# A change to a kernel

A Trainium2 kernel in Tile. Each change is traced through the code before it is run; then its result is given, and at the end why.

## The reference

~~~python
import math
import jax, jax.numpy as jnp
from jax import lax
import numpy as np
D_MODEL = 1024
BATCH = 1
SEQ = 2048
DEPTH = 1
D_MIX = D_MODEL
CONV_CH = D_MIX // 2
CONV_GROUPS = 8
CONV_WIDTH = 31
SB_HEADS = 8
SB_HEAD_DIM = 64
SB_WIDTH = SB_HEADS * SB_HEAD_DIM
Q_BLOCK = 128
D_FF = int(math.ceil((8 * D_MODEL / 3) / 256) * 256)
IN_COLS = 2 * CONV_CH + 3 * SB_WIDTH
EPS = 1e-6
kernel_name = "hymba_conformer_stickbreaking_sandwich"
def _rmsnorm(x, g):
    xf = x.astype(jnp.float32)
    y = xf * lax.rsqrt(jnp.mean(xf * xf, axis=-1, keepdims=True) + EPS)
    return (y * g.astype(jnp.float32)).astype(x.dtype)
def _layernorm(x, g, b):
    xf = x.astype(jnp.float32)
    mu = jnp.mean(xf, axis=-1, keepdims=True)
    var = jnp.mean(jnp.square(xf - mu), axis=-1, keepdims=True)
    y = (xf - mu) * lax.rsqrt(var + EPS)
    return (y * g.astype(jnp.float32) + b.astype(jnp.float32)).astype(x.dtype)
def _conformer_conv(val, gate, conv_w, conv_b, ln_g, ln_b):
    glu = val * jax.nn.sigmoid(gate)
    padded = jnp.pad(glu, ((0, 0), (CONV_WIDTH - 1, 0), (0, 0)))
    y = lax.conv_general_dilated(
        padded, conv_w.astype(glu.dtype), window_strides=(1,), padding="VALID",
        dimension_numbers=("NWC", "WIO", "NWC"), feature_group_count=CONV_CH)
    y = y + conv_b
    y = _layernorm(y, ln_g, ln_b)
    return jax.nn.silu(y)
def _stick_breaking(q, k, v):
    B, S = q.shape[0], q.shape[1]
    scale = 1.0 / math.sqrt(SB_HEAD_DIM)
    qh = jnp.transpose(q, (0, 2, 1, 3))
    kh = jnp.transpose(k, (0, 2, 1, 3))
    vh = jnp.transpose(v, (0, 2, 1, 3))
    nb = S // Q_BLOCK
    q_blocks = jnp.transpose(qh.reshape(B, SB_HEADS, nb, Q_BLOCK, SB_HEAD_DIM), (2, 0, 1, 3, 4))
    starts = jnp.arange(nb, dtype=jnp.int32) * Q_BLOCK
    key_pos = jnp.arange(S, dtype=jnp.int32)
    def one_block(args):
        qb, t0 = args
        z = jnp.einsum("bhqd,bhkd->bhqk", qb, kh,
                       preferred_element_type=jnp.float32) * scale
        q_pos = t0 + jnp.arange(Q_BLOCK, dtype=jnp.int32)
        mask = key_pos[None, :] < q_pos[:, None]
        log_beta = jax.nn.log_sigmoid(z)
        log_1m_beta = jnp.where(mask, jax.nn.log_sigmoid(-z), 0.0)
        between = lax.cumsum(log_1m_beta, axis=3, reverse=True) - log_1m_beta
        attn = jnp.where(mask, jnp.exp(log_beta + between), 0.0)
        return jnp.einsum("bhqk,bhkd->bhqd", attn.astype(vh.dtype), vh)
    out = lax.map(one_block, (q_blocks, starts))
    out = jnp.transpose(out, (1, 0, 3, 2, 4))
    return out.reshape(B, S, SB_HEADS, SB_HEAD_DIM)
def setup_inputs(seed: int = 0) -> dict:
    key = jax.random.key(seed)
    ks = jax.random.split(key, 16)
    nrm = jax.random.normal
    def gain(k, shape):
        return 1.0 + 0.05 * nrm(k, shape, jnp.float32)
    return {
        "x": nrm(ks[0], (BATCH, SEQ, D_MODEL), jnp.float32),
        "g_pre_mix": gain(ks[1], (DEPTH, D_MODEL)),
        "w_in": nrm(ks[2], (DEPTH, D_MODEL, IN_COLS), jnp.float32) * D_MODEL ** -0.5,
        "conv_w": nrm(ks[3], (DEPTH, CONV_WIDTH, 1, CONV_CH), jnp.float32) * CONV_WIDTH ** -0.5,
        "conv_b": 0.02 * nrm(ks[4], (DEPTH, CONV_CH), jnp.float32),
        "conv_ln_g": gain(ks[5], (DEPTH, CONV_CH)),
        "conv_ln_b": 0.02 * nrm(ks[6], (DEPTH, CONV_CH), jnp.float32),
        "attn_norm_g": gain(ks[7], (DEPTH, SB_HEADS, SB_HEAD_DIM)),
        "w_out": nrm(ks[8], (DEPTH, D_MIX, D_MODEL), jnp.float32) * D_MIX ** -0.5,
        "g_post_mix": gain(ks[9], (DEPTH, D_MODEL)),
        "g_pre_ffn": gain(ks[10], (DEPTH, D_MODEL)),
        "w_gate": nrm(ks[11], (DEPTH, D_MODEL, D_FF), jnp.float32) * D_MODEL ** -0.5,
        "w_up": nrm(ks[12], (DEPTH, D_MODEL, D_FF), jnp.float32) * D_MODEL ** -0.5,
        "w_down": nrm(ks[13], (DEPTH, D_FF, D_MODEL), jnp.float32) * D_FF ** -0.5,
        "g_post_ffn": gain(ks[14], (DEPTH, D_MODEL)),
    }
def reference(x, g_pre_mix, w_in, conv_w, conv_b, conv_ln_g, conv_ln_b, attn_norm_g,
              w_out, g_post_mix, g_pre_ffn, w_gate, w_up, w_down, g_post_ffn):
    B, S, _ = x.shape
    h = x
    for l in range(DEPTH):
        a = _rmsnorm(h, g_pre_mix[l])
        u = jnp.einsum("bsd,dc->bsc", a, w_in[l])
        c_val = u[..., :CONV_CH]
        c_gate = u[..., CONV_CH:2 * CONV_CH]
        qkv = u[..., 2 * CONV_CH:].reshape(B, S, 3, SB_HEADS, SB_HEAD_DIM)
        conv_out = _conformer_conv(c_val, c_gate, conv_w[l], conv_b[l], conv_ln_g[l], conv_ln_b[l])
        attn_out = _stick_breaking(qkv[:, :, 0], qkv[:, :, 1], qkv[:, :, 2])
        attn_out = _rmsnorm(attn_out, attn_norm_g[l]).reshape(B, S, SB_WIDTH)
        mixed = jnp.concatenate([conv_out, attn_out], axis=-1)
        y = jnp.einsum("bsc,cd->bsd", mixed, w_out[l])
        h = h + _rmsnorm(y, g_post_mix[l])
        f_in = _rmsnorm(h, g_pre_ffn[l])
        gt = jnp.einsum("bsd,df->bsf", f_in, w_gate[l])
        up = jnp.einsum("bsd,df->bsf", f_in, w_up[l])
        f = jnp.einsum("bsf,fd->bsd", jax.nn.silu(gt) * up, w_down[l])
        h = h + _rmsnorm(f, g_post_ffn[l])
    return h
_drawn_inputs = setup_inputs
def setup_inputs(seed=0):
    import zlib
    import numpy as np
    out = dict(_drawn_inputs(seed))
    spreads = {}
    factors = {'conv_b': 3.474, 'conv_ln_b': 6.38}
    for name, (base, spread) in spreads.items():
        noise = np.random.default_rng([zlib.crc32(name.encode()), seed]).standard_normal(out[name].shape)
        drawn = base * np.exp(spread * noise) if base else spread * noise
        out[name] = __import__('jax').numpy.asarray(drawn.astype(out[name].dtype))
    for name, factor in factors.items():
        out[name] = (out[name] * factor).astype(out[name].dtype)
    return out
~~~

## The kernel

This version passes the check below. Parts that the changes do not touch are left out, as marked.

~~~python
from contextlib import ExitStack
from itertools import cycle
import concourse.bass as bass
import concourse.tile as tile
from concourse import mybir
from concourse.masks import make_identity
from concourse._compat import with_exitstack
F32 = mybir.dt.float32
F32R = mybir.dt.float32r
BF16 = mybir.dt.bfloat16
AF = mybir.ActivationFunctionType
ALU = mybir.AluOpType
AX = mybir.AxisListType
PSUM = bass.MemoryType.PSUM
DRAM = bass.MemoryType.DRAM
P = 128
S = 2048
D = 1024
KT = D // P
CH = 512
CB = CH // P
# ... lines 22 to 24 left out
NF = FF // P
G = 512
NG = S // G
TT = G // P
# ... lines 29 to 63 left out
def at(line, pos):
# ... lines 65 to 72 left out
class Side:
# ... lines 74 to 80 left out
    def step(self):
        if self.over or (self.wait is not None and not self.wait()):
# ... lines 83 to 111 left out
def layer_kernel(ctx: ExitStack, tc: tile.TileContext, x, xT, g_pre_mix, w_in, conv_w, conv_b, ln_g, ln_b,
# ... lines 113 to 115 left out
    dp = ctx.enter_context(tc.tile_pool(name="scratch", bufs=1, space=DRAM))
    wp = ctx.enter_context(tc.tile_pool(name="weights", bufs=2))
    rp = ctx.enter_context(tc.tile_pool(name="rows", bufs=3))
# ... lines 119 to 128 left out
    def const(pool, name, src, shape):
        t = pool.tile(shape, F32, name=name)
        waiting.append((t, src))
# ... lines 132 to 137 left out
    def bank(name):
        return mm.tile([P, G], F32, tag="mm", name=name)
    def ev(name, dt=F32, n=G):
        return rp.tile([P, n], dt, tag="ev", name=name, bufs=4)
    def row(name):
        return rp.tile([P, D], F32, tag="row", name=name, bufs=4)
# ... lines 144 to 157 left out
    def load_w(w):
        src, n = w
        H = wp.tile([P, D], F32R, tag="wH", name="wH", bufs=3)
        L = wp.tile([P, D], F32R, tag="wL", name="wL", bufs=3)
        key = id(src), n
        raw = wp.tile([P, D], F32, tag="raw", name="raw")
        nc.sync.dma_start(raw, src[n])
        nc.scalar.activation(H, raw, AF.Copy)
        if key in kept:
# ... lines 167 to 169 left out
        kept[key] = dp.tile([P, D], F32, name=f"wL_{len(kept)}")
        nc.sync.dma_start(kept[key], L.bitcast(F32))
        return H, L
    def half_w(w):
        src, n = w
        r = wp.tile([P, D], F32, tag="raw", name="raw")
        H = wp.tile([P, D], F32R, tag="wH", name="wH", bufs=3)
        L = wp.tile([P, D], F32R, tag="wL", name="wL", bufs=3)
# ... lines 178 to 181 left out
    class Weights:
        def __init__(self, srcs, ahead=2, load=load_w):
# ... lines 184 to 188 left out
        def next(self):
            while len(self.tiles) < min(self.n + 1 + self.ahead, len(self.srcs)):
                self.tiles.append(self.load(self.srcs[len(self.tiles)]))
            self.n += 1
            return self.tiles[self.n - 1]
# ... lines 194 to 205 left out
    def to_col(rows, k, Hs, Ls, g, banks=bank):
        ps = banks("tps")
        for t in range(TT):
            nc.tensor.transpose(ps[:, t * P:(t + 1) * P], rows[t][:, k * P:(k + 1) * P], id32)
        H = Hs[k // 4][:, k % 4, :]
        nc.scalar.activation(H, ps, AF.Copy, scale=g[:, k:k + 1])
        nc.vector.scalar_tensor_tensor(Ls[k // 4][:, k % 4, :], ps, g[:, k:k + 1], H.bitcast(F32), ALU.mult,
                                       ALU.subtract)
    A = ExitStack()
# ... lines 215 to 217 left out
    xp = ctx.enter_context(tc.tile_pool(name="acts", bufs=1))
    C = ExitStack()
    fup = C.enter_context(tc.tile_pool(name="sums", bufs=1))
    vp = C.enter_context(tc.tile_pool(name="conv", bufs=1))
    ap = A.enter_context(tc.tile_pool(name="attn", bufs=2))
    pp = A.enter_context(tc.tile_pool(name="psum", bufs=2, space=PSUM))
# ... lines 224 to 297 left out
    def cols(rs, tiles, g, banks=bank):
# ... lines 299 to 301 left out
    def prep(g):
# ... lines 303 to 309 left out
        for k in range(KT):
            r = rows["x", g * TT + k // 2][:, k % 2, :]
            H = Hs[k // 4][:, k % 4, :]
# ... lines 313 to 316 left out
    def xtiles():
        Hs, Ls = [], []
        for hf in range(2):
            H = xp.tile([P, 4, G], F32R, tag="xH", name="xH", bufs=2)
            L = xp.tile([P, 4, G], F32R, tag="xL", name="xL", bufs=2)
# ... lines 322 to 325 left out
    def inproj(g, order):
# ... lines 327 to 332 left out
        for kind, c in order:
# ... lines 334 to 360 left out
            else:
                H = ev("qkH", F32R)
                L = ev("qkL", F32R)
# ... lines 364 to 378 left out
    def taps(g):
        acc = vp.tile([P, CB, G], F32, tag="acc", name="acc", bufs=1)
# ... lines 381 to 393 left out
        for _ in range(TAPLAG):
            yield 3
        yield from convnorm(g, acc)
    def convnorm(g, acc):
        for t in range(TT):
# ... lines 399 to 409 left out
            nc.vector.scalar_tensor_tensor(y, y, mv[:, 0:1], lng, ALU.subtract, ALU.mult)
            nc.vector.scalar_tensor_tensor(y, y, mv[:, 2:3], lnb, ALU.mult, ALU.add)
            s = vp.tile([P, CH], F32, tag="cs", name="cs", bufs=1)
            nc.scalar.activation(s, y, AF.Sigmoid)
            nc.gpsimd.tensor_tensor(s, y, s, ALU.mult)
            for _ in range(LAG):
                yield 3
            pt = pp.tile([P, G], F32, tag="cv", name="cps", bufs=1).rearrange("p (c t) -> p c t", c=CB)
            for c in range(CB):
                nc.tensor.transpose(pt[:, c, :], s[:, c * P:(c + 1) * P], id32)
            r = s.rearrange("p (c t) -> p c t", c=CB)
            nc.scalar.activation(r, pt, AF.Copy)
            nc.scalar.dma_start(conv[g][:, :, ts_], r)
        done.add(("conv", g))
    mc = {}
    def mix(g, tiles=None):
        yield need(("conv", g), ("attn", g))
        Hs, Ls = xtiles() if tiles is None else tiles()
        mc[g] = (Hs, Ls)
        for k in range(KT):
            if k < CB:
                m = ev("m")
                nc.sync.dma_start(m, conv[g][:, k, :])
            else:
                m = ma[g, k - CB]
            H = Hs[k // CB][:, k % CB, :]
            nc.scalar.activation(H, m, AF.Copy)
            nc.vector.tensor_tensor(Ls[k // CB][:, k % CB, :], m, H.bitcast(F32), ALU.subtract)
        done.add(("mix", g))
        yield 1
    ma = {}
    def attn(g):
# ... lines 442 to 450 left out
        def fetch(h, c):
# ... lines 452 to 455 left out
            return dict(h=h, c=c, K=K, V=V, A=[])
        def scores(u, j):
# ... lines 458 to 465 left out
            if diag:
                nc.vector.tensor_tensor(z[:, w - P:w], z[:, w - P:w], msk, ALU.add)
            om = ap.tile([P, G + 1], F32, tag="om", name="om", bufs=NOM)
            nc.gpsimd.tensor_copy(om[:, G:G + 1], hd_["prev"][j])
            nc.scalar.activation(om[:, G - w:G], z[:, 0:w], AF.Sigmoid, scale=-0.125)
            a = ap.tile([P, G], F32, tag="A", name="A", bufs=NA)
            nc.scalar.activation(a[:, 0:w], z[:, 0:w], AF.Sigmoid, scale=0.125)
            r = om[:, G - w:G + 1][:, ::-1]
            nc.vector.tensor_tensor_scan(r, r, z[:, 0:1].to_broadcast([P, w + 1]), one, ALU.mult, ALU.bypass)
            nc.gpsimd.tensor_tensor(a[:, 0:w], a[:, 0:w], om[:, G - w + 1:G + 1], ALU.mult)
# ... lines 476 to 478 left out
            u["A"].append(a)
            return w
        def values(u, b):
            hd_ = heads[u["h"]]
            diag = u["c"] == g
            if hd_["o"] is None:
# ... lines 485 to 487 left out
            pt = pp.tile([P, G], F32, tag="at", name="at")
            for j in range(q0 // P, TT):
                nc.tensor.transpose(pt[:, j * P:(j + 1) * P], u["A"][j][:, b * P:(b + 1) * P], id32)
# ... lines 491 to 498 left out
        def fold_halves(h):
# ... lines 500 to 505 left out
            pf = pp.tile([P, TT, 2, DH], F32, tag="at", name="pf")
            for j in range(TT):
                nc.tensor.transpose(pf[:, j, :, :].rearrange("p l d -> p (l d)"), oT[:, j * P:(j + 1) * P], id32)
            nc.vector.tensor_reduce(ot[:, :, h % 2, :], pf.rearrange("p t l d -> p t d l"), AX.X, ALU.add)
            if h % 2 == 1:
# ... lines 511 to 514 left out
                nc.vector.tensor_reduce(ss[:, 0, :], sq, AX.X, ALU.add)
                rstd_of(ss[:, 1, :], ss[:, 0, :], DH, "msa")
                nc.vector.tensor_tensor(o3, o3, ss[:, 1, :].unsqueeze(2).to_broadcast([P, 2 * TT, DH]), ALU.mult)
        def back(h):
            p = h // 2
            ot = pair[p]
            pt = pp.tile([P, G], F32, tag="at", name="po")
# ... lines 522 to 524 left out
            nc.scalar.activation(m, pt, AF.Copy, scale=ag[:, p:p + 1])
            ma[g, p] = m
        units = [(h, c) for h in range(NH) for c in range(g, -1, -1)]
        last = None
        later = []
        for n in range(len(units) + 1):
# ... lines 531 to 537 left out
            for i in range(TT):
                w = 0
                if u is not None:
                    w += scores(u, i)
                if last is not None:
                    w += values(last, i)
                later = [(k - 1, fn, a) for k, fn, a in later]
                while later and later[0][0] <= 0:
                    _, fn, a = later.pop(0)
                    if fn is back and g > 1:
                        yield need(("mix", g - 2))
                    fn(a)
                yield w
            if last is not None and last["c"] == 0:
                h = last["h"]
                oT = ap.tile([P, G], F32, tag="oT", name="oT", bufs=1)
                nc.scalar.activation(oT, heads[h]["o"], AF.Copy)
                heads[h]["oT"] = oT
                later.append((FOLD, fold_halves, h))
                if h % 2:
                    later.append((BACK, back, h))
            last = u
        for _, fn, a in later:
            if fn is back and g > 1:
                yield need(("mix", g - 2))
            fn(a)
        done.add(("attn", g))
    ys = {}
    def outproj(g, rows_, n=2):
        Hs, Ls = mc[g]
        wts = Weights([(w_out, n) for n in range(KT)])
        for e in range(2):
            es = slice(e * G, (e + 1) * G)
            for kp in range(0, CB, n):
                ws = [wts.next() for _ in range(n)]
                for t in range(TT):
                    us = slice(t * P, (t + 1) * P)
                    ps = bank("ops")
                    for i in range(2 * n):
                        k = 2 * kp + i
                        H, L = (h[k // CB][:, k % CB, us] for h in (Hs, Ls))
                        WH, WL = (m[:, i % 2 * G:(i % 2 + 1) * G] for m in ws[i // 2])
                        nc.tensor.matmul(ps, L, WH, start=i == 0, stop=False)
                        nc.tensor.matmul(ps, H, WH, start=False, stop=False)
                        nc.tensor.matmul(ps, H, WL, start=False, stop=i == 2 * n - 1)
                    if kp == 0:
                        nc.scalar.activation(rows_[t][:, es], ps, AF.Copy)
                    else:
                        nc.vector.tensor_tensor(rows_[t][:, es], ps, rows_[t][:, es], ALU.add)
# ... lines 587 to 589 left out
        done.add(("out", g))
    def big():
        t = [cm.tile([P, 2, D], F32, tag="big", name="big", bufs=2) for _ in range(2)]
        return [t[i // 2][:, i % 2, :] for i in range(TT)]
    gpo = []
    def residual(T, keep=False):
        for _ in residual_parts(T, keep):
            pass
    def residual_parts(T, keep):
        g, t = divmod(T, TT)
        if t == 0:
            gpo.append(gain(g_post_mix))
        y = ys[g][t]
        r, junk = row("xr"), row("junk")
# ... lines 604 to 607 left out
        nc.vector.scalar_tensor_tensor(y, y, rs, gpo[-1], ALU.mult, ALU.mult)
        for e in range(2):
            es = slice(e * G, (e + 1) * G)
            nc.gpsimd.tensor_tensor(y[:, es], y[:, es], r[:, es], ALU.add)
        nc.sync.dma_start(hd[T], y)
        rms_of(rstd2[:, T:T + 1], y, junk)
        done.add(("h", T))
        if keep:
            nc.scalar.activation(y, y, AF.Copy, scale=rstd2[:, T:T + 1])
            rows["h", T] = y
        yield
    HF = NF // 2
    add, sub, mult = ALU.add, ALU.subtract, ALU.mult
    W = (w_gate, w_up)
    def two(t):
        return t[:, 0:G], t[:, G:2 * G]
    def four(t):
        return [t[:, i, :] for i in range(4)]
    def f32(t):
        return t.bitcast(F32)
    def matmul(ps, a, b, **flags):
# ... lines 629 to 636 stand in the diff
        for k in range(KT):
            to_col([rows["h", g * TT + t] for t in range(TT)], k, Hs, Ls, gpf)
            for i, ts in enumerate((Hs, Ls)):
                store(f32(ts[k // 4][:, k % 4, :]), "fx", g, k, i)
            yield 1
    def c11(g):
        Hs, Ls = fx[g]
        t = cm.tile([P, 2, D], F32, tag="big", name="c11", bufs=2)
        cs = cycle([t[:, i // 2, i % 2 * G:(i % 2 + 1) * G] for i in range(4)])
        wts = Weights([(w, j) for j in range(HF) for w in W], 1)
        for j in range(HF):
            ws = [wts.next() for _ in W]
            pss = [bank("c11") for _ in W]
            for hf in range(2):
                for i, ((WH, WL), ps) in enumerate(zip(ws, pss)):
                    for k in range(4):
                        kc = slice((4 * hf + k) * P, (4 * hf + k + 1) * P)
                        for a, b, last in ((WL, Hs, False), (WH, Hs, False), (WH, Ls, k == 3)):
                            matmul(ps, a[:, kc], b[hf][:, k, :], start=hf == k == 0 and a is WL, stop=last)
                    c = next(cs)
# ... lines 657 to 668 stand in the diff
        wts = Weights([(w, j + HF) for j in range(HF) for w in W], load=half_w)
        for j in range(HF):
            for i in range(2):
                WH, WL = wts.next()
                ps = bank("p4")
                for k in range(4):
                    kc = slice(k * P, (k + 1) * P)
                    for a, b, last in ((WL, Hs, False), (WH, Hs, False), (WH, Ls, k == 3)):
                        matmul(ps, a[:, kc], b[0][:, k, :], start=k == 0 and a is WL, stop=last)
                c = ev("p4")
                nc.scalar.activation(c, ps, AF.Copy)
                store(c, "p4", g, i, j, eng=nc.scalar)
                yield 1
    def sums():
        def piece(w, j, e):
            t = fup.tile([P, G], F32, tag="sum", name="sum", bufs=3)
            nc.sync.dma_start(t, w[j][:, e * G:(e + 1) * G])
            return t
        late = []
        def combine(c, a, b, op, *key):
            nc.gpsimd.tensor_tensor(c, a, b, op)
# ... lines 690 to 696 stand in the diff
                yield 1
                combine(a22, a21, a22, add, "S", i, j, 5)
                yield 1
                combine(a21, a21, a11, sub, "S", i, j, 7)
                combine(a11, a22, a11, sub, "S", i, j, 6)
                yield 1
                flush(0)
                a12 = piece(w, j, 1)
                yield 1
                combine(a12, a12, a11, sub, "S", i, j, 3)
                yield 1
                flush(0)
# ... lines 709 to 744 stand in the diff
        b11, b21 = piece(k, 0), piece(k, 1)
        nc.scalar.activation(b22, p22, AF.Copy, scale=hi)
        yield
        nc.vector.scalar_tensor_tensor(t1, p12, lo, b11, mult, sub)
        nc.vector.scalar_tensor_tensor(t3, p12, lo, b22, mult, sub)
        nc.gpsimd.tensor_tensor(t1, t1, b21, sub)
        halves(3, b22)
        halves(7, t3)
        yield
# ... lines 754 to 764 stand in the diff
        g, k = divmod(T, TT)
        if k == 0:
            t = cm.tile([P, 2, D], F32, tag="big", name="tmp", bufs=2)
            tmp_[:] = [t[:, i // 2, i % 2 * G:(i % 2 + 1) * G] for i in range(4)]
        for _ in input_sums(g, k, tmp_, lambda name: pp.tile([P, G], F32, tag="at", name=name)):
            pass
    qkv = [(kind, c) for c in range(CB) for kind in ("q", "k", "v")]
    gv = [(kind, c) for c in range(CB) for kind in ("gate", "val")]
    def chain(gens):
        for gen in gens:
            yield from gen
    attn_s = Side(chain(attn(g) for g in range(NG)), 1 / (2 * NH * P * sum(16 * g + 10 for g in range(NG))), ("attn",))
    taps_s = Side(chain(taps(g) for g in range(NG)), 1 / (NG * (CB * CW + 3 * (TAPLAG + LAG * TT))), ("taps", "conv"))
    sums_s = Side(sums(), 1 / (15 * HF))
    fns = {"prep": (prep, 8), "qkv": (lambda g: inproj(g, qkv), 12), "gv": (lambda g: inproj(g, gv), 8),
           "out": (lambda g: outproj(g, big()), 8), "mix": (mix, 1), "fprep": (ffn_in, 8), "c11": (c11, 2 * HF),
           "p4": (p4, 2 * HF)}
    def each(fn):
        def gen(g):
            for t in range(TT):
                fn(g * TT + t)
# ... lines 786 to 792 left out
    for name, g, cost, *mid in PLAN:
        fn, total = fns[name]
        pos += cost
        todo = []
        for what, q, first, every, *some in mid:
            todo += [(first + every * n, t, quick[what], q * TT + t) for n, t in enumerate(some or range(TT))]
        todo.sort(key=lambda e: e[0])
        def due(n):
            while todo and n >= todo[0][0]:
                _, _, f_, q = todo.pop(0)
# ... lines 803 to 806 left out
        gen = fn(g)
        for r in beside(gen, total, [(sd, at(line, pos)) for sd, line in sides]):
# ... lines 809 to 815 left out
    while any([sd.step() for sd, _ in sides]):
        pass
    assert all(sd.over for sd, _ in sides)
    A.close()
    with ExitStack() as E:
        ep = E.enter_context(tc.tile_pool(name="late", bufs=1, reuse_waits="tile"))
        fb = E.enter_context(tc.tile_pool(name="fpsum", bufs=6, space=PSUM, reuse_waits="tile"))
        def gu(name):
            return fb.tile([P, G], F32, tag="gu", name=name)
        def operand(*slots, dt=F32R):
            return [pool.tile([P, 4, G], dt, tag=tag, name=f"{tag}_", bufs=2 if pool is xp else 1)
                    for pool, tag in slots]
        e = [(ep, f"e{i}") for i in range(6)]
        x2 = [(xp, "xH"), (xp, "xL")]
        def late():
            ts = operand(*e[0:4])
            return ts[0:2], ts[2:4]
        for _ in mix(NG - 1, late):
            pass
        for r in gen:
            pass
# ... lines 837 to 848 stand in the diff
                kc = slice(k * P, (k + 1) * P)
# ... lines 850 to 866 stand in the diff
            if ("p4", g, i, j) in stored:
                A["p4"] = ra[:, 0:G]
                nc.sync.dma_start(A["p4"], stored["p4", g, i, j])
            else:
# ... lines 871 to 879 stand in the diff
                H, L = A[4] = two(rp.tile([P, D], F32R, tag="row", name="a22h", bufs=4))
                nc.scalar.activation(H, ra[:, 0:G], AF.Copy)
                A["L"] = lambda H=H, L=L: dve(L, ra[:, 0:G], f32(H), sub)
            for r, ns in raws:
                H = wp.tile([P, D], F32R, tag="wH", name="wH", bufs=3)
                L = wp.tile([P, D], F32R, tag="wL", name="wL", bufs=3)
                for n, h, l, t in zip(ns, two(H), two(L), two(r)):
                    nc.scalar.activation(h, t, AF.Copy)
                    nc.gpsimd.tensor_tensor(l, t, f32(h), sub)
                    A[n] = h, l
                yield
        u = {}
        def dve(*args):
            tc.keep_in_program_order(nc.vector.tensor_tensor(*args))
# ... lines 894 to 931 stand in the diff
                    self.mul(self.b2, 6, True)
                def second(self):
                    self.u2 = next(u_)
                    dve(self.u2, self.b2, self.s1, add)
                def split(self):
                    if "L" in self.A:
                        self.A["L"]()
            b = Block(0)
            for _ in b.ahead:
                pass
            b.split()
            b.first()
            b.second()
            behind = []
            for n in range(NB):
                b3 = gu("b3")
                b.mul(b3, 5, True)
                nxt = Block(n + 1) if n + 1 < NB else None
                for fn, *args in behind:
                    fn(*args)
                c11 = result(b.i, (1, 1), b.c11)
                b.mul(b.b2, 7, False)
                u3 = next(u_)
                dve(u3, b.b2, b.s1, add)
                p4_ = b.A.get("p4")
                if p4_ is not None:
                    dve(p4_, u3, p4_, add)
                dve(u3, b3, u3, add)
# ... lines 960 to 965 stand in the diff
                    nxt.second()
                if p4_ is None:
                    b.mul(b.b2, 4, False)
                c22()
                if nxt:
                    next(nxt.ahead)
                    nxt.split()
                if p4_ is None:
                    p4_ = b.b2
                    dve(p4_, p4_, b.s1, add)
                c21 = result(b.i, (2, 1), p4_)
                b.mul(b3, 3, False)
                c21()
# ... lines 979 to 992 stand in the diff
                for p in parts[max(t - 1, 0):t + 1][::-1]:
# ... lines 994 to 1017 stand in the diff
        wr, ur = (cycle(four(t)) for t in raw_)
        wHr, wLr, uHr, uLr = (cycle(four(t)) for t in (*hl, *x5))
        c11s, s1s, u2s, u3s = (four(t) for t in operand(*r[2:4], *e[4:6], dt=F32))
        hrows = [t[:, i:i + 2, :].rearrange("p a t -> p (a t)") for t in operand(*e[0:4], dt=F32) for i in (0, 2)]
        gm = gain(g_post_ffn)
        junk = free[0]
        def fetch(g, n, j):
            w, t = next(wr), next(ur)
            plain = {1: (j, 0), 2: (j + HF, 0), 3: (j + HF, 1)}
            if n in plain:
# ... lines 1028 to 1035 stand in the diff
            nc.scalar.activation(UH, t, AF.Copy)
            nc.vector.tensor_tensor(UL, t, f32(UH), sub)
            return WH, WL, UH, UL
        ss = {}
        def squares(T, c, t, eng=nc.gpsimd):
            g, q = T // (2 * TT), T % (2 * TT)
            if g not in ss:
                ss[g] = sp.tile([P, 2, 8], F32, tag="ss8", name="ss")
            nc.scalar.activation(junk, t, AF.Square, scale=D ** -0.5, accum_out=ss[g][:, c, q:q + 1])
            eng.tensor_tensor(t, t, gm[:, c * G:(c + 1) * G], mult)
        def finish(T, r, cs):
            ms = sp.tile([P, 1], F32, tag="msf", name="msf", bufs=4)
            g, q = T // (2 * TT), T % (2 * TT)
            nc.gpsimd.tensor_scalar(ms, ss[g][:, 0, q:q + 1], ss[g][:, 1, q:q + 1], EPS, add, add)
            rs = sp.tile([P, 1], F32, tag="rs", name="rs", bufs=4)
            nc.gpsimd.tensor_tensor(rs, ms, nhalf[:, 0:1], ALU.pow)
            for (c, t) in enumerate(cs):
                cs_ = slice(c * G, (c + 1) * G)
                nc.vector.scalar_tensor_tensor(r[:, cs_], t, rs, r[:, cs_], mult, add)
            nc.sync.dma_start(out[T * P:(T + 1) * P, :], r)
        LASTJ = 3
        slots = [(g, n, j) for g in (0, NG - 2) for n in (1, 2, 6, 7, 4, 5, 3) for j in range(HF)]
        got = []
        jobs = []
        new = cycle((lambda: [gu("dps") for _ in range(TT)],
                     lambda: [gu("dps"), gu("dps"), bank("dps"), bank("dps")]))
        pss = None
        def slot(i, t, ps):
            g, n, j = slots[i]
            WH, WL, UH, UL = got[i]
            tc_ = slice(t * P, (t + 1) * P)
            for a, b, first, last in ((UL, WH, n in (1, 6, 5) and j == 0, False), (UH, WH, False, False),
                                      (UH, WL, False, j == HF - 1)):
                tc.keep_in_program_order(matmul(ps, a[:, tc_], b, start=first, stop=last))
        for i, (g, n, j) in enumerate(slots):
            TA, TB = g * TT, (g + 1) * TT
            while len(got) < min(i + 4, len(slots)):
                got.append(fetch(*slots[len(got)]))
            if j == 0 and n in (1, 6, 5):
                pss = next(new)()
            ending = i >= len(slots) - LASTJ
            if not ending:
                for t, ps in enumerate(pss):
# ... lines 1079 to 1082 left out
            if j == HF - 1:
                for t, ps in enumerate(pss):
                    if n == 1:
                        nc.scalar.activation(s1s[t], ps, AF.Copy)
                    elif n == 2:
                        nc.scalar.activation(c11s[t], ps, AF.Copy)
                        jobs.append((squares, TA + t, 0, c11s[t]))
                    elif n in (6, 7):
                        nc.vector.tensor_tensor((u2s if n == 6 else u3s)[t], ps, s1s[t], add)
                    elif n == 4:
                        nc.vector.tensor_tensor(s1s[t], ps, s1s[t], add)
                        jobs.append((squares, TB + t, 0, s1s[t]))
                    elif n == 5:
                        nc.vector.tensor_tensor(u3s[t], ps, u3s[t], add)
                        jobs.append((squares, TB + t, 1, u3s[t]))
                        jobs.append((finish, TB + t, hrows[t], (s1s[t], u3s[t])))
                    else:
# ... lines 1100 to 1102 left out
                        nc.vector.tensor_tensor(u2s[t], ps, u2s[t], add)
# ... lines 1104 to 1106 left out
                        else:
                            jobs.append((squares, TA + t, 1, u2s[t]))
                            jobs.append((finish, TA + t, hrows[TT + t], (c11s[t], u2s[t])))
            elif jobs:
                fn, *args = jobs.pop(0)
                fn(*args)
        assert not jobs
    C.close()
def _layout(inputs):
    import numpy as np
    a = {k: np.asarray(v) for k, v in inputs.items()}
    def cols(w):
        w = w.reshape(KT, P, -1, P)
        return np.ascontiguousarray(w.transpose(2, 1, 0, 3)).reshape(-1, P, D)
    def halves(w):
        w = w.reshape(CB, 2, P, 2, G)
        return np.ascontiguousarray(w.transpose(3, 0, 2, 1, 4)).reshape(-1, P, D)
    def part(v):
        return np.ascontiguousarray(v.reshape(-1, P).T)
    return [
        ("x", a["x"].reshape(S, D)),
        ("xT", np.ascontiguousarray(a["x"].reshape(NG, G, CB, 2, P).transpose(0, 2, 4, 3, 1))),
        ("g_pre_mix", part(a["g_pre_mix"])),
        ("w_in", cols(a["w_in"])),
        ("conv_w", np.ascontiguousarray(a["conv_w"].reshape(CW, CB, P).transpose(2, 1, 0))),
        ("conv_b", part(a["conv_b"])),
        ("conv_ln_g", a["conv_ln_g"].reshape(CH)),
        ("conv_ln_b", a["conv_ln_b"].reshape(CH)),
        ("attn_norm_g", part(a["attn_norm_g"])),
        ("w_out", halves(a["w_out"])),
        ("g_post_mix", a["g_post_mix"].reshape(D)),
        ("g_pre_ffn", part(a["g_pre_ffn"])),
        ("w_gate", cols(a["w_gate"])),
        ("w_up", cols(a["w_up"])),
        ("w_down", a["w_down"].reshape(NF, P, D)),
        ("g_post_ffn", a["g_post_ffn"].reshape(D)),
    ]
def kernel(**inputs):
# ... lines 1145 to 1147 left out
    from concourse import mybir as _mybir
    from concourse.bass_utils import run_bass_kernel_spmd as _run
    nc = _bacc.Bacc("TRN2", target_bir_lowering=False, num_devices=1)
    arrays, args = {}, []
    for name, a in _layout(inputs):
        a = _np.ascontiguousarray(a)
        arrays[f"in_{name}_dram"] = a
        args.append(nc.dram_tensor(f"in_{name}_dram", a.shape, _mybir.dt.from_np(a.dtype), kind="ExternalInput").ap())
    args.append(nc.dram_tensor("out_0_dram", (S, D), _mybir.dt.float32, kind="ExternalOutput").ap())
    with _tile.TileContext(nc, schedule_with_timeline_sim=True) as tc:
        layer_kernel(tc, *args)
    r = _run(nc, [arrays], core_ids=[0])
    return r.results[0]["out_0_dram"].reshape(1, S, D)
~~~

## The check

Each version is built for the chip and then run in the instruction-level simulator with its race detector on. The run must end, and the outputs must be finite and agree with the reference within bounds. A version can fail by a data race, a semaphore race, a deadlock, NaN or inf, wrong values, a read of memory that it has not written, or a refusal by the build. The simulator fills memory that was never written with NaN and refuses most reads of bytes that still belong to an earlier tile. Tile gives a tile its slot at its first write; tiles of one tag take their slots in the order in which the code first writes them, while other ready work may be reordered; a deadlock over slots is found when the kernel is built.

## Change 1, to the kernel above

~~~diff
--- before.py
+++ after.py
@@ -629,8 +629,12 @@
         return nc.tensor.matmul(ps, a, b, skip_group_check=True, **flags)
     stored = {}
     def store(t, *key, eng=nc.sync):
-        stored[key] = dp.tile([P, t.shape[-1]], F32, name="_".join(str(k) for k in key))
+        stored[key] = dp.tile([P, *t.shape[1:]], F32, name="_".join(str(k) for k in key))
         eng.dma_start(stored[key], t)
+    def part(t, k, n, *key, eng=nc.sync):
+        if key not in stored:
+            stored[key] = dp.tile([P, n, G], F32, name="_".join(str(k) for k in key))
+        eng.dma_start(stored[key][:, k, :], t)
     fx = {}
     def ffn_in(g):
         Hs, Ls = fx[g] = xtiles()
@@ -657,12 +661,15 @@
                     nc.scalar.activation(c, ps, AF.Copy)
                     store(c, "c11", g, i, j, hf, eng=nc.scalar)
                     yield 0.5
-    def sum_in(g, n, H, L):
+    def sums_split(HL, k, t, eng=nc.gpsimd):
+        H, L = (m[:, k, :] for m in HL)
+        nc.scalar.activation(H, t, AF.Copy)
+        eng.tensor_tensor(L, t, f32(H), sub)
+    def sum_in(g, n, H, L, eng=nc.vector):
         for k in range(4):
             t = ev("sumin")
-            nc.sync.dma_start(t, stored["B", g, n, k])
-            nc.scalar.activation(H[:, k, :], t, AF.Copy)
-            nc.vector.tensor_tensor(L[:, k, :], t, f32(H[:, k, :]), sub)
+            nc.sync.dma_start(t, stored["B", g, n][:, k, :])
+            sums_split((H, L), k, t, eng)
     def p4(g):
         Hs, Ls = ([xp.tile([P, 4, G], F32R, tag=tag, name=tag, bufs=2)] for tag in ("xH", "xL"))
         sum_in(g, 4, Hs[0], Ls[0])
@@ -690,7 +697,12 @@
             late.append((c, *key))
         def flush(n):
             while len(late) > n:
-                store(*late.pop(0))
+                t, kind, *key, m = late.pop(0)
+                if kind == "S":
+                    ns = (6, 5) if m in (6, 5) else (7, 3)
+                    part(t, ns.index(m), 2, kind, *key, ns)
+                else:
+                    store(t, kind, *key, m)
         for j in range(HF):
             for i, w in enumerate(W):
                 a21, a22, a11 = piece(w, j + HF, 0), piece(w, j + HF, 1), piece(w, j, 0)
@@ -709,36 +721,32 @@
         for j in range(HF):
             b12, b11, b22 = piece(w_down, j, 1), piece(w_down, j, 0), piece(w_down, j + HF, 1)
             yield 1
-            combine(b11, b12, b11, sub, "wd", 5, j)
+            combine(b11, b12, b11, sub, "wd", j, 5)
             yield 1
-            combine(b12, b12, b22, sub, "wd", 7, j)
-            combine(b22, b22, b11, sub, "wd", 6, j)
+            combine(b12, b12, b22, sub, "wd", j, 7)
+            combine(b22, b22, b11, sub, "wd", j, 6)
             yield 1
             flush(0)
             b21 = piece(w_down, j + HF, 0)
             yield 1
-            combine(b21, b21, b22, sub, "wd", 4, j)
+            combine(b21, b21, b22, sub, "wd", j, 4)
             yield 1
             flush(0)
-    def input_sums(g, k, tmp, banks=bank, fs=None, hs=None):
+    def input_sums(g, k, tmp, banks=bank, t4=None):
         def turn(k, name):
             ps = banks(name)
             for t in range(TT):
                 nc.tensor.transpose(ps[:, t * P:(t + 1) * P], rows["h", (g + 1) * TT + t][:, k * P:(k + 1) * P], id32)
             return ps
         def piece(k, i):
-            t = next(fs) if fs else ev("piece")
+            t = ev("piece")
             nc.sync.dma_start(t, stored["fx", g, k, i])
             return t
         def halves(n, t):
-            if hs is None:
-                store(t, "B", g, n, k)
-                return
-            H, L = next(hs), next(hs)
-            nc.scalar.activation(H, t, AF.Copy)
-            nc.gpsimd.tensor_tensor(L, t, f32(H), sub)
-            store(f32(H), "B", g, n, k, 0)
-            store(f32(L), "B", g, n, k, 1)
+            if n == 4 and t4:
+                sums_split(t4, k, t)
+            else:
+                part(t, k, TT, "B", g, n)
         lo, hi = gpf[:, k:k + 1], gpf[:, k + 4:k + 5]
         t1, b22, t3, t2 = tmp
         p12, p22 = turn(k, "b12"), turn(k + 4, "b22")
@@ -754,11 +762,11 @@
         nc.gpsimd.tensor_tensor(t2, b22, t1, sub)
         halves(5, t1)
         halves(6, t2)
-        t4, b21 = piece(k + 4, 0), piece(k + 4, 1)
+        t, b21 = piece(k + 4, 0), piece(k + 4, 1)
         yield
-        nc.vector.tensor_tensor(t4, t4, t2, sub)
-        nc.vector.tensor_tensor(t4, t4, b21, add)
-        halves(4, t4)
+        nc.vector.tensor_tensor(t, t, t2, sub)
+        nc.vector.tensor_tensor(t, t, b21, add)
+        halves(4, t)
         yield
     tmp_ = []
     def tprep(T):
@@ -837,12 +845,14 @@
         for r in outproj(NG - 1, big()):
             pass
         free = [t[:, 0:G] for t in gl] + [vp.tile([P, CH], F32, tag=n, name=n, bufs=1) for n in ("cy", "cs")]
-        free += four(vp.tile([P, CB, G], F32, tag="acc", name="accf", bufs=1))
+        acc = vp.tile([P, CB, G], F32, tag="acc", name="accf", bufs=1)
+        sums3, us = acc[:, 0:3, :], four(acc)[0:3]
+        free += [acc[:, 3, :]]
         free += [fup.tile([P, G], F32, tag="rb", name="rbf")]
         free += [fup.tile([P, G], F32, tag="sum", name="sumf", bufs=3) for _ in range(3)]
         free += [lng, lnb]
         s1_, u_ = cycle(free[0:2]), cycle(free[3:6])
-        gs, us = cycle(free[6:12]), cycle(free[12:15])
+        gs = cycle(free[6:12])
         def product(ps, n, A, B, start):
             (AH, AL), (BH, BL) = A[n], B[n]
             for k in range(4):
@@ -850,17 +860,10 @@
                 for a, b, first, last in ((AL, BH, k == 0, False), (AH, BH, False, False), (AH, BL, False, k == 3)):
                     tc.keep_in_program_order(
                         matmul(ps, a[:, kc], b[:, k, :], start=start and first, stop=last))
-        def operands(g, slots):
-            B = {}
+        def operands(g, slots, eng=nc.vector):
             for n, sl in slots:
-                B[n] = operand(*sl)
-                if ("B", g, n, 0) in stored:
-                    sum_in(g, n, *B[n])
-                    continue
-                for i, t in enumerate(B[n]):
-                    for k in range(4):
-                        nc.sync.dma_start(f32(t[:, k, :]), stored["B", g, n, k, i])
-            return B
+                B[g][n] = operand(*sl)
+                sum_in(g, n, *B[g][n], eng)
         def weights(g, i, j, A):
             ra = row("a22")
             A["c11"] = ra[:, G:2 * G]
@@ -871,9 +874,8 @@
                 nc.sync.dma_start(ra[:, 0:G], W[i][j + HF][:, G:2 * G])
             raws = []
             for ns in ((6, 5), (7, 3)):
-                r = wp.tile([P, D], F32, tag="raw", name="raw")
-                for t, n in zip(two(r), ns):
-                    nc.sync.dma_start(t, stored["S", i, j, n])
+                r = wp.tile([P, D], F32, tag="raw", name="raw") if ns[0] == 6 else row("raw2")
+                nc.sync.dma_start(r, stored["S", i, j, ns].rearrange("p n t -> p (n t)"))
                 raws.append((r, ns))
             yield
             if "p4" not in A:
@@ -894,38 +896,43 @@
         def result(i, at, c):
             if i:
                 return lambda: dve(u[at], c, u[at], mult)
-            s = u[at] = next(gs)
-            nc.scalar.activation(s, c, AF.Sigmoid)
-            return lambda: dve(s, c, s, mult)
+            u[at] = next(gs)
+            nc.scalar.activation(u[at], c, AF.Silu)
+            return lambda: None
         def hidden(g, j):
             a11, a12, a21, a22 = u[1, 1], u[2, 1], u[1, 2], u[2, 2]
-            s1, s2, s4 = (next(us) for _ in range(3))
+            s1, s2, s4 = us
             dve(s1, a21, a22, add)
             dve(s2, s1, a11, sub)
             dve(a21, a21, a11, sub)
             dve(s4, a12, s2, sub)
-            late.extend((t, "u", g, n, j)
-                        for n, t in ((1, a11), (4, a22), (7, a21), (2, a12), (5, s1), (6, s2), (3, s4)))
+            for n, t in ((1, a11), (4, a22), (7, a21), (2, a12)):
+                late.append([1, t, "u", g, n, j])
+            late.append([1, sums3, "u3", g, j])
         late = []
         def flush(n):
-            for _ in range(min(n, len(late))):
-                store(*late.pop(0))
-        blocks = [(i, j) for j in range(HF) for i in range(2)]
-        def five(g, B, todo):
+            for e in late:
+                e[0] -= 1
+            while n and late and late[0][0] < 0:
+                store(*late.pop(0)[1:])
+                n -= 1
+        blocks = [(g, i, j) for g in (0, NG - 2) for j in range(HF) for i in range(2)]
+        B = {0: {}, NG - 2: {}}
+        def five(early, todo):
             NB = len(blocks)
             class Block:
                 def __init__(self, n):
                     self.n = n
-                    self.i, self.j = blocks[n]
+                    self.g, self.i, self.j = blocks[n]
                     self.A = {}
-                    self.ahead = weights(g, *blocks[n], self.A)
+                    self.ahead = weights(*blocks[n], self.A)
                     next(self.ahead)
                     self.s1 = next(s1_)
                     self.c11 = self.A["c11"]
-                    nc.sync.dma_start(self.s1, stored["c11", g, self.i, self.j, 0])
-                    nc.sync.dma_start(self.c11, stored["c11", g, self.i, self.j, 1])
+                    nc.sync.dma_start(self.s1, stored["c11", self.g, self.i, self.j, 0])
+                    nc.sync.dma_start(self.c11, stored["c11", self.g, self.i, self.j, 1])
                 def mul(self, ps, n, start):
-                    product(ps, n, self.A, B, start)
+                    product(ps, n, self.A, B[self.g], start)
                     flush(2)
                 def first(self):
                     self.b2 = gu("b2")
@@ -960,6 +967,8 @@
                 if nxt:
                     next(nxt.ahead)
                     nxt.first()
+                for fn, *args in early.get(n, ()):
+                    fn(*args)
                 c11()
                 c22 = result(b.i, (2, 2), u3)
                 if nxt:
@@ -979,14 +988,17 @@
                 dve(b3, b3, b.u2, add)
                 behind = [(result(b.i, (1, 2), b3),)]
                 if b.i:
-                    behind.append((hidden, g, b.j))
+                    behind.append((hidden, b.g, b.j))
                 behind += todo.get(n, ())
                 b = nxt
             for fn, *args in behind:
                 fn(*args)
-            flush(9)
-        B = operands(0, [(6, x2), (5, x2), (7, e[4:6]), (3, e[0:2])])
-        todo = {}
+            assert next(more, None) is None
+            for _ in range(9):
+                flush(2)
+        operands(0, [(6, x2), (5, x2), (7, e[4:6]), (3, e[0:2])])
+        R = []
+        last = NG - 2
         def steps():
             parts = [residual_parts((NG - 1) * TT + t, True) for t in range(TT)]
             for t in range(TT + 1):
@@ -994,24 +1006,20 @@
                     next(p)
                 yield
             t = rp.tile([P, D], F32, tag="gain", name="tmp", bufs=1)
-            tmp = [*two(t), free[15], free[2]]
-            fs, hs = (cycle(four(operand(e[i], dt=dt)[0])) for i, dt in ((2, F32), (3, F32R)))
+            tmp = [*two(t), free[12], free[2]]
+            B[last][4] = operand(*e[2:4])
             for k in range(TT):
-                yield from input_sums(NG - 2, k, tmp, bank, fs, hs)
-        more = steps()
-        for n in range(16):
-            todo[n] = [(next, more, None)] * (1 if n < 5 else 2 - n % 2)
-        R = []
-        B2 = {}
-        def second():
+                yield from input_sums(last, k, tmp, bank, B[last][4])
             M.close()
             R.append(ctx.enter_context(tc.tile_pool(name="ffnt", bufs=1, side="right", reuse_waits="tile")))
-            r = [(R[0], f"t{i}") for i in range(4)]
-            B2.update(operands(NG - 2, [(6, r[0:2]), (5, r[2:4])]))
-        todo[16] = [(second,)]
-        five(0, B, todo)
-        B2.update(operands(NG - 2, [(7, e[4:6]), (3, e[0:2]), (4, e[2:4])]))
-        five(NG - 2, B2, {})
+            for n in range(2):
+                operands(last, [(6 - n, [(R[0], f"t{2 * n + i}") for i in range(2)])], nc.gpsimd)
+                yield
+        more = steps()
+        todo = {n: [(next, more)] * (1 if n < 5 else 2 - n % 2) for n in range(16)}
+        todo[17] = todo[18] = [(next, more)]
+        todo[2 * HF - 1] = [(operands, last, [(3, e[0:2])], nc.gpsimd)]
+        five({2 * HF - 1: [(operands, last, [(7, e[4:6])])]}, todo)
         r = [(R[0], f"t{i}") for i in range(4)]
         hl, x5 = operand(*x2), operand(*x2)
         raw_ = operand(*r[0:2], dt=F32)
@@ -1028,8 +1036,8 @@
                 f, c = plain[n]
                 nc.sync.dma_start(w, w_down[f][:, c * G:(c + 1) * G])
             else:
-                nc.sync.dma_start(w, stored["wd", n, j])
-            nc.sync.dma_start(t, stored["u", g, n, j])
+                nc.sync.dma_start(w, stored["wd", j, n])
+            nc.sync.dma_start(t, stored["u3", g, j][:, (5, 6, 3).index(n), :] if n in (5, 6, 3) else stored["u", g, n, j])
             WH, WL, UH, UL = (next(r) for r in (wHr, wLr, uHr, uLr))
             nc.scalar.activation(WH, w, AF.Copy)
             nc.gpsimd.tensor_tensor(WL, w, f32(WH), sub)
~~~

### Trace

1. Inventory, in diff order.
   - `store` keeps all free dims of `t`. New `part` fills slice k of a DRAM tile `[P, n, G]`.
   - `sums_split` and `sum_in` read `stored["B", g, n][:, k, :]` through tag `ev` (4 slots), with an engine parameter.
   - `flush` in `sums` pairs S pieces (6,5) and (7,3). The `wd` keys are reordered.
   - `input_sums` loses `fs`/`hs`; n = 4 goes straight into SBUF tiles `t4`.
   - `free` shrinks because `acc` is cut into `sums3` plus one slice.
   - `operands` fills `B[g][n]`. `weights` moves the (7,3) raw tile from tag `raw` to tag `row`.
   - `result` uses `AF.Silu`. `hidden` and `flush` use delay counters and a `u3` store.
   - The two `five` calls become one over 44 blocks. `steps`, `todo` and `early` change, and `fetch` uses the new keys.

2. S keys. `late` holds `(c, "S", i, j, 5)`; `t, kind, *key, m` gives key `[i, j]`, m = 5, ns = (6, 5). `part(t, 1, 2, "S", i, j, (6, 5))` writes slice 1. The reader takes `stored["S", i, j, ns]` for the same two tuples and flattens `p n t -> p (n t)`; `zip(ns, two(H), ...)` pairs 6 with the first half and 5 with the second. 7 and 3 go the same way, so all four slices are written before use. For `wd`, `store(t, "wd", j, 5)` meets `stored["wd", j, n]`; n = 3 is plain.

3. B keys. `tprep` passes no `t4`, so all five n's go by `part(t, k, TT, "B", g, n)` for k = 0..3, and `p4` reads n = 4 in that form. For g = 2, `halves` writes 3, 7, 5, 6 to DRAM and splits 4 into `B[last][4] = operand(*e[2:4])`. H is written by the activation, L by GpSimd out of SBUF, never PSUM. Name `t4` is now the pair, and the old tile is renamed `t` throughout.

4. `free` indices. The old code used up to `free[15]` as the last element: 4 `gl` + 2 + 4 + 1 + 3 + 2 = 16. New: 4 + 2 + 1 + 1 + 3 + 2 = 13. So `free[0:2]`, `[2]`, `[3:6]`, `[6:12]`, `[12]` are all in range, and `free[12]` is `lnb`, as `free[15]` was. `sums3 = acc[:, 0:3, :]` is disjoint from `acc[:, 3, :]`.

5. Is a `gs` buffer overwritten before its store is traced? Six buffers, four per pair. Pair 0 uses 0 (1,1), 1 (2,2), 2 (2,1), 3 (1,2). Its `hidden` runs in iteration n = 2 after mul 5. There `result` (1,1) takes 4; mul 7's flush brings counters to 0; nxt.first's flush to -1 and stores buffers 0 and 1. (2,2) takes 5. With p4 present, (2,1) then takes 0, already stored; mul 3's flush stores 3 and 2; (1,2) takes 1, already stored. `sums3` goes out at n = 3's mul 5, and is rewritten at n = 4. Without p4, mul 4 makes it sooner. Every overwrite is traced after its store.

6. End of the list: the last `hidden` leaves five entries at 1; nine calls of `flush(2)` store 0, 2, 2, 1. `fetch` maps 5, 6, 3 to slices 0, 1, 2, matching `us` = s1, s2, s4. All u keys exist.

7. Counting `steps`: 5 yields, 4 per k for 4 k's = 16, then 2: 23. `todo` calls: 5 for n < 5; n = 5..15 gives 6×1 + 5×2 = 16; then 17 and 18: 23 in all. No call raises StopIteration, and the 24th in the assert returns None.

8. Are operands in place for group 2? HF = 11, group 2 starts at block 22. Call 22 runs at iteration 18 and sets `B[2][6]`; call 23 sets `B[2][5]`. Block 22's first (mul 6) is traced at n = 21. `early[21]` sets `B[2][7]` after n = 21's mul 7, the last reader of `B[0][7]` in e4, e5. `todo[21]` runs at n = 22, before its mul 3 and after n = 21's mul 3, the last reader of e0, e1. `B[2][4]` filled by call 21. Each waits only on readers already traced.

9. Does tag `row` deadlock with `raw2` added? In group 0 p4 is stored (B[0] has no 4). Order around n = 2: ra_2, raw2_2, xr_0, junk_0, ra_3, raw2_3, xr_1, junk_1. When raw2_3 wants a slot, ra_2, xr_0, junk_0, ra_3 may be live. The second stage of part 0 frees xr_0 and shows no new row tile; block 2's tail frees ra_2 without needing raw2_3, since mul 6 of block 3 comes from tag `raw`. raw2_3's own readers need a `wH` slot; three slots, and the one due held block 2's (6,5), freed after mul 5 at n = 2.

10. Group 2 adds a22h. At its first write ra_n, a22h_n, ra_{n+1}, raw2_{n+1} can fill all four. It waits on ra_n, whose last reader is c11 of block n: Silu on ScalarE, or a `dve` that precedes `nxt.split()` in the kept order. Neither depends on a22h_{n+1}. raw2_{n+1} can be freed too. The cycle does not form. Lines 604 to 607 are left out; the verdict rests on the printed part.

11. M is closed in call 22, after the last `turn` on `rows["h", ...]`. This is later in the code than before, and the new pool's first writes follow it. Pieces on `ev`: four per k, consumed by instructions that need no further ev tile; sumin tiles blocked on e4 or e0 wait only on earlier matmuls.

12. Silu: the Trainium skill's ScalarE page lists `Silu` among the activation functions, out = func(scale·in + bias), which equals the reference's x·sigmoid(x). It reads PSUM or SBUF fp32 and writes SBUF; for i = 1 `dve(u, c, u, mult)` follows on that tile. What remains open is the simulator's treatment of it.

13. Weighing: no fault traced. The riskiest new access is `row("raw2")` on four slots, closed by c11 and the second residual stage's last read of xr_0 not needing the blocked tile; next is `gs` reuse, closed by step 5. The forecast is that the version passes.

Verdict before the run: it passes the check (chance of passing: 77 in 100).

### Result

The version passed the check. It also gave the right result on a Trainium2 chip.

## Why change 1 passed

A near version produced NaN or inf:

~~~text
NonfiniteError: B_2_4_0_18565 has 65536 nan elements, 25%
~~~

From that version to this one (the hunks that bear on the fault; 7 others are left out):

~~~diff
--- before.py
+++ after.py
@@ -737,20 +740,12 @@
             return ps
         def piece(k, i):
-            t = next(fs) if fs else ev("piece")
+            t = ev("piece")
             nc.sync.dma_start(t, stored["fx", g, k, i])
             return t
         def halves(n, t):
-            if hs is None:
+            if n == 4 and t4:
+                sums_split(t4, k, t)
+            else:
                 part(t, k, TT, "B", g, n)
-                return
-            H, L = next(hs), next(hs)
-            nc.scalar.activation(H, t, AF.Copy)
-            nc.gpsimd.tensor_tensor(L, t, f32(H), sub)
-            made.extend(((H, n, 0), (L, n, 1)))
-        def put():
-            for t, n, i in made:
-                part(f32(t), k, TT, "B", g, n, i, eng=nc.scalar)
-            made.clear()
-        made = []
         lo, hi = gpf[:, k:k + 1], gpf[:, k + 4:k + 5]
         t1, b22, t3, t2 = tmp
@@ -765,16 +760,13 @@
         halves(7, t3)
         yield
-        put()
         nc.gpsimd.tensor_tensor(t2, b22, t1, sub)
         halves(5, t1)
         halves(6, t2)
-        t4, b21 = piece(k + 4, 0), piece(k + 4, 1)
+        t, b21 = piece(k + 4, 0), piece(k + 4, 1)
         yield
-        put()
-        nc.vector.tensor_tensor(t4, t4, t2, sub)
-        nc.vector.tensor_tensor(t4, t4, b21, add)
-        halves(4, t4)
+        nc.vector.tensor_tensor(t, t, t2, sub)
+        nc.vector.tensor_tensor(t, t, b21, add)
+        halves(4, t)
         yield
-        put()
     tmp_ = []
     def tprep(T):
@@ -869,14 +861,8 @@
                     tc.keep_in_program_order(
                         matmul(ps, a[:, kc], b[:, k, :], start=start and first, stop=last))
-        def operands(g, slots):
-            B = {}
+        def operands(g, slots, eng=nc.vector):
             for n, sl in slots:
-                B[n] = operand(*sl)
-                if ("B", g, n) in stored:
-                    sum_in(g, n, *B[n])
-                    continue
-                for i, t in enumerate(B[n]):
-                    nc.sync.dma_start(f32(t), stored["B", g, n, i])
-            return B
+                B[g][n] = operand(*sl)
+                sum_in(g, n, *B[g][n], eng)
         def weights(g, i, j, A):
             ra = row("a22")
@@ -1000,13 +989,15 @@
                 behind = [(result(b.i, (1, 2), b3),)]
                 if b.i:
-                    behind.append((hidden, g, b.j))
+                    behind.append((hidden, b.g, b.j))
                 behind += todo.get(n, ())
                 b = nxt
             for fn, *args in behind:
                 fn(*args)
+            assert next(more, None) is None
             for _ in range(9):
                 flush(2)
-        B = operands(0, [(6, x2), (5, x2), (7, e[4:6]), (3, e[0:2])])
-        todo = {}
+        operands(0, [(6, x2), (5, x2), (7, e[4:6]), (3, e[0:2])])
+        R = []
+        last = NG - 2
         def steps():
             parts = [residual_parts((NG - 1) * TT + t, True) for t in range(TT)]
@@ -1017,21 +1008,17 @@
             t = rp.tile([P, D], F32, tag="gain", name="tmp", bufs=1)
             tmp = [*two(t), free[12], free[2]]
-            fs, hs = (cycle(four(operand(e[i], dt=dt)[0])) for i, dt in ((2, F32), (3, F32R)))
+            B[last][4] = operand(*e[2:4])
             for k in range(TT):
-                yield from input_sums(NG - 2, k, tmp, bank, fs, hs)
-        more = steps()
-        for n in range(16):
-            todo[n] = [(next, more, None)] * (1 if n < 5 else 2 - n % 2)
-        R = []
-        B2 = {}
-        def second():
+                yield from input_sums(last, k, tmp, bank, B[last][4])
             M.close()
             R.append(ctx.enter_context(tc.tile_pool(name="ffnt", bufs=1, side="right", reuse_waits="tile")))
-            r = [(R[0], f"t{i}") for i in range(4)]
-            B2.update(operands(NG - 2, [(6, r[0:2]), (5, r[2:4])]))
-        todo[16] = [(second,)]
-        five(0, B, todo)
-        B2.update(operands(NG - 2, [(7, e[4:6]), (3, e[0:2]), (4, e[2:4])]))
-        five(NG - 2, B2, {})
+            for n in range(2):
+                operands(last, [(6 - n, [(R[0], f"t{2 * n + i}") for i in range(2)])], nc.gpsimd)
+                yield
+        more = steps()
+        todo = {n: [(next, more)] * (1 if n < 5 else 2 - n % 2) for n in range(16)}
+        todo[17] = todo[18] = [(next, more)]
+        todo[2 * HF - 1] = [(operands, last, [(3, e[0:2])], nc.gpsimd)]
+        five({2 * HF - 1: [(operands, last, [(7, e[4:6])])]}, todo)
         r = [(R[0], f"t{i}") for i in range(4)]
         hl, x5 = operand(*x2), operand(*x2)
~~~

The fragile place is the final piece of `input_sums` for k = 3, reached only as often as `todo` calls `next` on `more`.

In the near version, `halves` put the n = 4 results into `made`. The DRAM write sat in a `put()` after the generator's last `yield`. `steps` had 5 + 4×4 = 21 yields, and `todo` made 5 + 6×1 + 5×2 = 21 calls. Call 21 stopped at the last `yield` of k = 3, so that `put()` was never traced. Slices k = 0..2 were put when the generator was resumed.

`B_2_4_0` is group 2, n = 4, H half: 128×4×512 = 262144 elements. One slice is 65536, exactly the 25% in the message. The first read, `nc.sync.dma_start(f32(t), stored["B", g, n, i])`, met the fill. `B_2_4_1` lacked the same slice by the same code; the message names only the first.

Here `sums_split(t4, k, t)` runs before the yield and writes `B[last][4]` in SBUF, with no DRAM tile between. `steps` now has 23 yields against 23 calls, and `assert next(more, None) is None` resumes it once more. The yields of `steps` are bare, so that `next` would return None at a remaining yield too; the assert cannot reject one, and the count is what shows that none remains.

The rule comes from the code: a generator's statements after its last reached `yield` emit nothing. The kernel before the change stored inside `halves`, ahead of the yield.

The trace in hindsight. The forecast was right. Steps 3, 7 and 8 decided it: n = 4 is split straight into `operand(*e[2:4])`, 23 calls meet 23 yields, and "`B[2][4]` filled by call 21". They close the real risk, though the danger of work after the last yield is not named. Step 4's "4 `gl`" is a guess, since `gl` is defined in left-out lines; step 9 leans on the residual's left-out lines 604 to 607. The pass settles the `row` slot doubts of steps 9 and 10 and the simulator's treatment of `AF.Silu` in step 12; the right result on the chip covers Silu there.

To carry over. When a generator is advanced by a fixed schedule, count its yields against the `next` calls and check that no write a later read needs stands after the last yield reached.
